# A change to a kernel

A Trainium2 kernel in raw Bass. Each change is traced through the code before it is run; then its result is given, and at the end why.

## The inputs

From the reference program:

~~~python
D_MODEL = 1024
BATCH = 1
SEQ = 256
DEPTH = 1
GRID_W = 64
CTX_LEN = 256
N_BRANCH = 3
BRANCH_WIDTH = D_MODEL // 2
POOL_WINDOWS = (2, 4, 8, 16)
POOL_GROUPS = len(POOL_WINDOWS)
POOL_GROUP_DIM = BRANCH_WIDTH // POOL_GROUPS
DIFF_HEAD_DIM = 64
DIFF_HEADS = BRANCH_WIDTH // (2 * DIFF_HEAD_DIM)
DIFF_V_DIM = 2 * DIFF_HEAD_DIM
DIFF_QK_WIDTH = DIFF_HEADS * 2 * DIFF_HEAD_DIM
DIFF_V_WIDTH = DIFF_HEADS * DIFF_V_DIM
ROPE_AXIS_FREQS = DIFF_HEAD_DIM // 4
ROPE_THETA = 10000.0
Q_BLOCK = 128
RWKV_HEAD = 64
RWKV_HEADS = BRANCH_WIDTH // RWKV_HEAD
RWKV_WIDTH = RWKV_HEADS * RWKV_HEAD
DECAY_LORA = 64
AAA_LORA = 64
GATE_LORA = 128
RWKV_SPLITS = (RWKV_WIDTH, RWKV_WIDTH, RWKV_WIDTH, 2 * DECAY_LORA, 2 * AAA_LORA, GATE_LORA)
RWKV_IN = 3 * RWKV_WIDTH + 2 * DECAY_LORA + 2 * AAA_LORA + GATE_LORA
IN_SPLITS = (BRANCH_WIDTH, DIFF_QK_WIDTH, DIFF_QK_WIDTH, DIFF_V_WIDTH, RWKV_IN, N_BRANCH * D_MODEL)
N_GROUPS = 4
EXPERTS_PER_GROUP = 8
TOP_K = 2
N_MOD = 6
def setup_inputs(seed=0):
    out = dict(first_inputs(seed))
    for name, value in second_inputs(seed + 1).items():
        if name != "x":
            out[name + "_2"] = value
    return out
def setup_inputs(seed=0):
    import zlib
    import numpy as np
    out = dict(_drawn_inputs(seed))
    spreads = {}
    factors = {'norm1_g': 2.801,
     'pool_scale': 2.903,
     'q_norm_g': 6.383,
     'k_norm_g': 5.819,
     'lambda_qk': 8.0,
     'subln_g': 4.424,
     'decay_w2': 4.473,
     'aaa_a2': 3.102,
     'k_k': 3.183,
     'gn_w': 6.814,
     'gn_b': 7.977,
     'mla_q_norm_2': 8.0,
     'mla_kv_norm_2': 8.0,
     'na_rel_bias_2': 28.394,
     'swa_sinks_2': 56.404}
    for name, (base, spread) in spreads.items():
        noise = np.random.default_rng([zlib.crc32(name.encode()), seed]).standard_normal(out[name].shape)
        drawn = base * np.exp(spread * noise) if base else spread * noise
        out[name] = jnp.asarray(drawn.astype(out[name].dtype))
    for name, factor in factors.items():
        out[name] = (out[name] * factor).astype(out[name].dtype)
    return out
~~~

## The kernel

This version passes the check below. Parts that the changes do not touch are left out, as marked.

~~~python
import math
from contextlib import ExitStack
import numpy as np
import concourse.bass as bass
from concourse import mybir
F32 = mybir.dt.float32
U32 = mybir.dt.uint32
I32 = mybir.dt.int32
ALU = mybir.AluOpType
ACT = mybir.ActivationFunctionType
AX = mybir.AxisListType.X
P = 128
# ... lines 13 to 23 left out
CH = 64
NCH = T // CH
NE, NG, EPG = 32, 4, 8
# ... lines 27 to 63 left out
def constants():
# ... lines 65 to 72 left out
    c["restart"] = np.tile((np.arange(T) % CH != 0).astype(np.float32), (P, 1))
# ... lines 74 to 76 left out
    for d in range(2):
        before = a < b if d == 0 else a > b
        upto = a <= b if d == 0 else a >= b
        after = a > b if d == 0 else a < b
        own = np.arange(P)[:, None] // 64 == d
        stack.append(np.concatenate([np.where(own, before & bd, before), upto], 1))
        diag.append(np.concatenate([after & bd, before & ~bd], 1))
# ... lines 84 to 94 left out
    for w in POOL_WINDOWS:
        lo = np.clip(np.arange(SEQ) - w // 2, 0, SEQ - 1)
        hi = np.clip(np.arange(SEQ) + w // 2 - 1, 0, SEQ - 1)
        cnt.append(1.0 / (hi - lo + 1))
# ... lines 99 to 151 left out
class Side:
    def __init__(self, nc, eng, name, full, back, chain, reads, named):
        self.nc, self.eng, self.name = nc, eng, name
        self.full, self.back, self.chain = full, back, chain
        self.reads, self.named = reads, named
# ... lines 157 to 160 left out
        if self.it is None or key not in self.step:
            return value
        return value + self.it * self.step[key]
    def take(self):
        bank, n = self.reads[self.n_read]
        self.n_read += 1
        self.eng.wait_ge(self.full, self.at("full", n))
        return bank
    def gives(self, ins):
        ins.then_inc(self.back, 1)
        self.n_back += 1
        self.eng.wait_ge(self.back, self.at("back_" + self.name, self.n_back))
    def given(self, ins):
        ins.then_inc(self.back, 1)
        self.n_back += 1
# ... lines 176 to 184 left out
def build(nc, dram, out):
    with ExitStack() as ctx:
# ... lines 187 to 217 left out
        banks = [ctx.enter_context(nc.psum_tensor(f"bank{i}", [P, 512], F32)) for i in range(8)]
# ... lines 219 to 235 left out
        full, chain = S("product_complete"), {n: S(f"{n}_step") for n in ("act", "dve")}
# ... lines 237 to 248 left out
        reads = {"act": [], "dve": []}
        tile_free = []
        act_s = Side(nc, nc.scalar, "act", full, back["act"], chain["act"], reads["act"], S)
        dve_s = Side(nc, nc.vector, "dve", full, back["dve"], chain["dve"], reads["dve"], S)
# ... lines 253 to 282 left out
        SC = {}
        for hh, (stack, power, seed) in enumerate(((15360, 20736, 23808), (16384, 21760, 24064))):
            SC[hh] = dict(
                SK=region(stack, 1024, "p (d j n) -> p d j n", d=2, j=4),
                MA=region(power, 512, "p (j n) -> p j n", j=4),
                Ad=region(power + 512, 256, "p (j n) -> p j n", j=4),
                Bo=region(power + 768, 256, "p (j n) -> p j n", j=4),
                Pt=region(seed, 256, "p (j n) -> p j n", j=4),
# ... lines 291 to 294 left out
        HALVES = (slice(0, 64), slice(64, 128))
# ... lines 296 to 298 left out
        def decay_of(step):
            c = chunks(step)
            at = small[:, c[0]:c[0] + 1]
            return bass.AP(at.tensor, at.offset, [at.ap[0], (4 * NCH + c[1] - c[0], 2), (NCH, 4), (0, 64)])
# ... lines 303 to 327 left out
        before, item_row = region(4936, NE), region(4968, SPARE + 1)
# ... lines 329 to 385 left out
        def keys_at(x):
            lo, hi = (512 * (x - 1), 4096 + 512 * (x - 1)) if x else (19456, 19968)
            at = region(lo, 1)
            return [bass.AP(at.tensor, at.offset + CH * z, [at.ap[0], (hi - lo, 2), (2 * CH, NCH // 2), (1, CH)]) for z in range(2)]
        def rate_and_key(x):
            return keys_at(x) if x < 4 else keys_at(x)[::-1]
        def key_pair(x, c):
            lo, hi = (512 * (x - 1), 4096 + 512 * (x - 1)) if x else (19456, 19968)
            return region((lo if c < NCH // 2 else hi) + 2 * CH * (c % (NCH // 2)), 2 * CH)
# ... lines 395 to 404 left out
        HALF = HALVES
        def diff_pairs():
            out = []
            for h in range(4):
                for qt in range(2):
                    qs = slice(qt * P, (qt + 1) * P)
                    out.append(pair(len(out), ATT, [(q_in[r, h, qs], k_in[r, h, :]) for r in HALF], T,
                                    [lambda x, h=h: v_in[:, x, h * P:(h + 1) * P]], w1a[:, h, qs], comb=True))
            return out
        def behind_zeros(part):
            return bass.AP(no_bias.tensor, no_bias.offset, [no_bias.ap[0], (part.offset - no_bias.offset, 2), (1, SEQ)])
        def even_pairs():
# ... lines 417 to 419 left out
            for hp in range(4):
                for i in range(4):
                    nk, qs = T if i >= 2 else CTX, slice(i * P, (i + 1) * P)
                    out.append(pair(len(out), base, [(qf[0:96, h, qs], kf[0:96, h, 0:nk]) for h in (2 * hp, 2 * hp + 1)],
                                    nk, heads(mv, hp), osb[:, hp, qs]))
            for hp in range(4):
                for i in range(4):
                    nk, qs = T if i >= 2 else CTX, slice(i * P, (i + 1) * P)
                    bias = [behind_zeros(nab[:, h, (i - 2) * SEQ:(i - 1) * SEQ]) for h in (2 * hp, 2 * hp + 1)] if i >= 2 else None
                    out.append(pair(len(out), base, [(naq[r, hp, qs], nak[r, hp, 0:nk]) for r in HALF],
# ... lines 430 to 432 left out
        def swa_pairs():
            out = []
            for j in range(8):
                for qt in range(2):
                    qs = slice(qt * P, (qt + 1) * P)
                    band = swa_c[:, qt * T:(qt + 1) * T].rearrange("p (s t) -> p s t", s=2)
                    out.append(pair(len(out), ATT2, [(oq[r, j, qs], okk[r, :]) for r in HALF], T,
# ... lines 440 to 457 left out
        def _(pe):
            st = {"n": 0, "rr": 0, "unit": 0, "loop": None, "banks": 8, "full": full, "back": back, "ring": ring_full, "free": tile_free}
            gave = {"act": 0, "dve": 0}
            last_user = [None] * 8
# ... lines 462 to 467 left out
            def job(reader, own=False):
                b = 7 if own else st["rr"] % st["banks"]
                st["rr"] += not own
                if last_user[b] is not None:
                    who, n = last_user[b]
                    pe.wait_ge(st["back"][who], at("back_" + who, n))
                return b, reader
            def done(j, last):
                b, reader = j
                last.then_inc(st["full"], 1)
                st["n"] += 1
                gave[reader] += 1
                last_user[b] = (reader, gave[reader])
                reads[reader].append((banks[b], st["n"]))
# ... lines 482 to 485 left out
            def unit(n=1):
# ... lines 487 to 492 left out
                if o + n == UPT:
                    st["free"].append(st["n"] + 1)
# ... lines 495 to 498 left out
            def mm(o, l, r, start, stop, **kw):
                return nc.tensor.matmul(o, l, r, start=start, stop=stop, **kw)
            def phase(k):
                if st["n"]:
                    pe.wait_ge(full, st["n"])
# ... lines 504 to 510 left out
            def modulation(g):
# ... lines 512 to 523 left out
                if k < KD - 1:
                    last.then_inc(full, 1)
# ... lines 526 to 578 left out
            def project(m_tiles, cols, reader, normed=None):
                n = cols.stop - cols.start
                for m in range(m_tiles):
                    j = job(reader)
# ... lines 583 to 621 left out
            def project_tok(reader, src=A, between=lambda i: None):
                w = [unit(4) for _ in range(KD)]
                st["free"][-2] = st["free"][-1] = st["n"] + 4
                for i in range(4):
                    j = job(reader)
# ... lines 627 to 630 left out
            def attention(name, pairs, between=lambda u: None):
# ... lines 632 to 634 left out
                for u in range(n + 3):
                    if u < n:
                        it = pairs[u]
                        js = [job("act"), job("act")]
                        last = [None, None]
                        for c in range(0, it["nk"], SEQ):
                            for x in range(2):
                                l, r = it["qk"][x]
                                last[x] = mm(banks[js[x][0]][:, c:c + SEQ], l, r[:, c:c + SEQ], True, True)
                        for x in range(2):
                            done(js[x], last[x])
                        scored[name].append(([reads["act"][-2], reads["act"][-1]], gave["act"]))
# ... lines 647 to 675 left out
            def turned_out(m):
# ... lines 677 to 684 left out
                marks.setdefault("turned_out", []).append((banks[j[0]], st["n"]))
            def ffn_down(n, name):
# ... lines 687 to 692 left out
                for m in range(KD // 2):
                    js = [None] * 7
                    for part, ks in enumerate(DOWN):
                        w = unit(UPT)
                        final = part == len(DOWN) - 1
# ... lines 698 to 701 left out
                        for x, (l, r, weights, tokens) in enumerate((
                                (lambda k: a(0, 0, k), x11, 0, 0), (lambda k: a(0, 1, k), x21, 0, 0), (s4, x22, 3, 0),
                                (s2, t2, 1, 2), (s3, t3, 2, 3), (s1, t1, 1, 1), (lambda k: a(1, 1, k), t4, 0, 4))):
                            if part == 0:
                                js[x] = job("dve")
                            if weights:
                                pe.wait_ge(S("weights_summed_" + name), 3 * tile + weights)
                            if tokens and m == 0:
                                pe.wait_ge(S("hidden_summed_" + name), 4 * part + tokens)
                            for k in ks:
                                last = mm(banks[js[x][0]][:, 0:q], l(k - ks[0]), r(k), k == 0, k == FH - 1)
                            if final:
                                done(js[x], last)
                        if not final:
                            last.then_inc(full, 1)
                            st["n"] += 1
                        marks["down_" + name].append(st["n"])
# ... lines 719 to 803 left out
            for x in range(8):
# ... lines 805 to 809 left out
                rooted.append(gave["act"])
# ... lines 811 to 818 left out
                if x >= 4:
# ... lines 820 to 824 left out
                    keys_rooted.append(gave["act"])
# ... lines 826 to 842 left out
            for part, (wname, src) in enumerate((("w2", u_w), ("a2", u_a))):
                for jt in range(4):
                    js = [job("act"), job("act")]
                    for d in range(2):
                        last = mm(banks[js[d][0]][:, :], sw1[wname][64 * d:64 * d + 64, jt * P:(jt + 1) * P],
                                  src[64 * d:64 * d + 64, :], True, True)
                        done(js[d], last)
                    marks["lora"][part, jt] = gave["act"]
                    second_slab(AT_LORA + 4 * part + jt)
            for jt in range(4):
                j = job("act")
                last = mm(banks[j[0]][:, 0:SEQ], sw1["g2"][:, jt * P:(jt + 1) * P], u_g, True, True)
                done(j, last)
            branch = [lambda k: pool_out[:, k, :], lambda k: att_out[:, k, :], lambda k: rwo[:, k, :]]
            marks["gated"] = {}
            def gated(m, n):
                j = job("act")
                for k in range(KD):
                    last = mm(banks[j[0]][:, 0:SEQ], unit(), A[:, k, LAT], k == 0, k == KD - 1)
                done(j, last)
                marks["gated"][m, n] = gave["act"]
                j = job("dve")
                for k in range(JT):
                    if n == 2 and m == 0:
                        pe.wait_ge(S("rwkv_out"), k + 1)
                    last = mm(banks[j[0]][:, 0:SEQ], unit(), branch[n](k), k == 0, k == JT - 1)
                done(j, last)
            pe.wait_ge(back["dve"], pooled)
            pe.wait_ge(S("heads_normed"), 4)
            for what, of in BEHIND:
                if what == "mods":
                    for g in of:
                        modulation(g)
                else:
                    for m in of:
                        gated(m, 0)
                        if m == EARLY - 2:
                            modulation_out()
                        gated(m, 1)
            phase(1)
            st["banks"] = 8
            def quad(o, l, r, start=True, stop=True):
                for hh in range(2):
                    h = slice(64 * hh, 64 * hh + 64)
                    last = mm(o[h], l[h], r[h], start, stop)
                return last
            def ar(d, jt, c):
                x = 4 * d + jt
                return ARL[:, x, c - 4, :] if c >= NCH // 2 else ARC[:, x, c, :]
            def stacks(step):
                two = 128 if step >= NCH // 2 else 64
                for d in range(2):
                    js = [job("dve"), job("dve")]
                    c = chunks(step)[d]
                    for jt in range(4):
                        both = key_pair(4 * d + jt, c)
                        for part in (d, 1 - d):
                            for hh, h in enumerate(HALVES):
                                b = banks[js[hh][0]][:, :].rearrange("p (j n) -> p j n", j=4)
                                ins = mm(b[HALVES[part], jt, 0:two], both[h, CH * part:CH * part + CH],
# ... lines 903 to 908 stand in the diff
                cs = chunks(step)
                tk = lambda c: slice(c * CH, (c + 1) * CH)
                ready = {}
                for d in range(2):
                    j = job("act")
                    for jt in range(4):
                        last = nc.tensor.transpose(banks[j[0]][:, jt * P:(jt + 1) * P], key_pair(4 * d + jt, cs[d]), ident)
                    done(j, last)
                for hh, h in enumerate(HALVES):
                    j = job("dve")
                    b = banks[j[0]][:, 0:256].rearrange("p (j n) -> p j n", j=4)
                    for jt in range(4):
                        for d in range(2):
                            last = mm(b[HALVES[d], jt, :], ar(d, jt, cs[d])[h, 0:64], key_pair(4 * d + jt, cs[d])[h, CH * d:CH * d + CH], True, True)
                    done(j, last)
                for first in ([cs[1]] if cs[0] == cs[1] + 1 else [cs[0] - 1, cs[1]]):
                    j = job("act")
                    for jt in range(4):
                        last = nc.tensor.transpose(banks[j[0]][:, jt * P:(jt + 1) * P],
                                                   region(17408 + 512 * jt + CH * first, 2 * CH), ident)
                    done(j, last)
                values = gave["act"]
                squared, seeded, keyed, mixed = {}, {}, {}, {}
                across = gave["dve"]
                if step not in AHEAD:
                    stacks(step)
                for level in range(5):
                    for hh in range(2):
                        w = SC[hh]
                        if level == 0:
                            pe.wait_ge(back["dve"], across - 1 + hh)
                            if step not in AHEAD:
                                pe.wait_ge(S("stack_in"), 2 * (step - AHEAD.stop) + hh + 1)
                        else:
                            pe.wait_ge(back["act"], squared[hh])
                        if level == 1:
# ... lines 945 to 950 stand in the diff
                            for jt in range(4):
                                last = quad(b[:, jt, :], w["MA"][:, jt, 64:128], w["Pt"][:, jt, :])
                            done(j, last)
                            seeded[hh] = gave["dve"]
                        if level < 4:
                            j = job("act")
                            b = banks[j[0]][:, :].rearrange("p (j n) -> p j n", j=4)
                            for jt in range(4):
                                for d, g in enumerate(HALVES):
                                    mk = w["SK"][g, d, jt, 0:64] if level == 0 else w["MA"][g, jt, 0:64]
                                    ak = w["Ad"][g, jt, :] if level == 0 else w["MA"][g, jt, 64:128]
                                    if level < 3:
                                        mm(b[g, jt, 0:64], ak, mk, True, True)
                                    last = mm(b[g, jt, 64:128], mk, ak, True, True)
                            done(j, last)
                            squared[hh] = gave["act"]
                    if level == 3 and step:
                        for hh, h in enumerate(HALVES):
                            pe.wait_ge(S("state_ready"), step)
                            pe.wait_ge(back["act"], keyed[hh])
                            j = job("dve")
                            b = banks[j[0]][:, 0:256].rearrange("p (j n) -> p j n", j=4)
                            for jt in range(4):
                                for d in range(2):
                                    last = mm(b[HALVES[d], jt, :], ar(d, jt, cs[d])[h, 0:64], wkv[h, d, jt, :], True, True)
                            done(j, last)
                    if level == 0:
                        pe.wait_ge(back["act"], values)
                        for hh in range(2):
                            j = job("act")
                            b = banks[j[0]][:, 0:256].rearrange("p (j n) -> p j n", j=4)
                            for jt in range(4):
                                for d in range(2):
                                    k = HALVES[1 - d]
                                    last = mm(b[HALVES[d], jt, :], SC[hh]["SK"][k, d, jt, 0:64], UV[d][k, jt, hh, :], True, True)
                            done(j, last)
                            keyed[hh] = gave["act"]
                by_unit = lambda j: banks[j[0]][:, :].rearrange("p (d j n) -> p d j n", d=2, j=4)
                by_tile = lambda j: banks[j[0]][:, 0:256].rearrange("p (j n) -> p j n", j=4)
                near, far, solved = {}, {}, {}
                for hh in range(2):
                    w = SC[hh]
                    pe.wait_ge(back["dve"], seeded[hh])
                    pe.wait_ge(back["act"], keyed[hh])
                    near[hh] = job("act")
                    for jt in range(4):
                        last = quad(by_tile(near[hh])[:, jt, :], w["Pt"][:, jt, :], w["X"][:, jt, :], jt == 0, jt == 3)
                    done(near[hh], last)
                    mixed[hh] = gave["act"]
                for hh in range(2):
                    w = SC[hh]
                    pe.wait_ge(back["act"], mixed[hh])
                    far[hh] = job("act")
                    for jt in range(4):
                        last = quad(by_tile(far[hh])[:, jt, :], w["Bo"][:, jt, :], w["MA"][:, jt, 0:64])
                    done(far[hh], last)
                    mixed[hh] = gave["act"]
                for hh in range(2):
                    w = SC[hh]
                    pe.wait_ge(back["act"], mixed[hh])
                    for jt in range(4):
                        for g in HALVES:
                            last = mm(by_tile(near[hh])[g, jt, :], w["Pt"][g, jt, :], w["MA"][g, jt, 64:128], False, True,
# ... lines 1014 to 1016 left out
                each = [(d, jt, hh, h) for d in range(2) for jt in range(4) for hh, h in enumerate(HALVES)]
# ... lines 1018 to 1031 left out
                if lat:
                    for d, jt, hh, h in each:
                        last = mm(y[h, d, jt, :], SC[hh]["SK"][:, d, jt, 64:128], UV[d][:, jt, hh, :], False, d + jt == 4)
# ... lines 1035 to 1068 left out
            js = [job("dve"), job("dve")]
            for k in range(KD):
                normed_in("n2", k, False, True)
                for i in range(2):
                    last = mm(banks[js[i][0]][:, 0:36], A[:, k, CTX + i * P:CTX + (i + 1) * P],
                              sw1["router"][:, k * 36:(k + 1) * 36], k == 0, k == KD - 1)
                    if k == KD - 1:
                        done(js[i], last)
# ... lines 1077 to 1107 left out
            def two_experts(reader, src, tiles):
                j = job(reader)
                for t in range(tiles):
# ... lines 1111 to 1116 left out
                    if t < tiles - 1:
                        last.then_inc(st["full"], 1)
# ... lines 1119 to 1188 left out
            st.update(n=PER["n"], unit=BODY * UPT, rr=0, full=full_x, back=back_x, ring=ring_x, free=free_x)
            gave.update(act=PER["act"], dve=PER["dve"])
            for x, who in enumerate(ORDER):
                last_user[x % 8] = (who, ORDER[:x + 1].count(who))
# ... lines 1193 to 1216 left out
            last_user[:] = [None] * 8
# ... lines 1218 to 1310 left out
            for x in range(9):
                project(1, slice(0, T) if x == 8 else LAT, "act", "n5" if x == 0 else None)
                copied.append(gave["act"])
# ... lines 1314 to 1336 left out
        def _(act):
# ... lines 1338 to 1344 left out
            def norm(name, sq, cols, after=None, halves=False, pairs=None):
# ... lines 1346 to 1349 left out
                for k in range(KD):
                    if halves:
                        act.wait_ge(back["dve"], marks[after]["dve"] + k // 2 + 1)
                        a.signals(f(sq[:, k, LAT], H[:, k, LAT], ACT.Square), "squared_" + name)
                        continue
# ... lines 1355 to 1360 left out
                a.gives(f(rs_t[:, 0:n // 4], b[:, 0:n // 4], ACT.Sqrt, bias=eps_c[:, 0:1], scale=1.0 / D))
            def modulate(name, cols, shift):
                late = name == "n1"
                for k in range(KD):
                    if cols.start != 0 and k % 2:
                        continue
# ... lines 1367 to 1370 left out
                    if late and k % 2:
                        continue
# ... lines 1373 to 1379 left out
            def copies(n, dst, scale=1.0):
                for x in range(n):
                    b = a.take()
                    o = dst(x)
                    a.given(f(o, view(b, o), ACT.Copy, scale=scale))
# ... lines 1385 to 1390 left out
            def attention(name, pairs, between=lambda u: None):
                n = len(pairs)
                for u in range(n + 2):
# ... lines 1394 to 1403 left out
                    if 0 <= u - 2 < n:
                        it = pairs[u - 2]
                        for x in range(len(it["pv"])):
                            b = a.take()
                            a.given(f(it["t"][x][:, 0:it["nk"]], b[:, 0:it["nk"]], ACT.Copy))
# ... lines 1409 to 1413 left out
            def modulation(x):
                if x % KD == KD - 1:
                    b = a.take()
                    a.given(f(rs_t[:, :], b[:, :], ACT.Copy))
# ... lines 1418 to 1431 left out
            for x in range(8):
# ... lines 1433 to 1439 left out
                a.gives(f(rs2[:, x % 2, 0:n], b[:, 0:n], ACT.Sqrt, bias=eps_c[:, 2:3] if x < 4 else eps_c[:, 0:1],
# ... lines 1441 to 1455 left out
                b = a.take()
                a.given(f(gate_at(m, n), b[:, 0:SEQ], ACT.Tanh, scale=0.5))
            act.wait_ge(S("lam_dots"), 1)
            f(small[:, LM + 2:LM + 4], small[:, LM:LM + 2], ACT.Exp).then_inc(S("lam_exp"), 1)
            attention("diff", diff_pairs(), second_slab)
            second_slab(AT_NORM - 1)
            act.wait_ge(S("diff_evac"), 1)
            for h in range(4):
                a.signals(f(w1b[:, h, :], w1a[:, h, :], ACT.Square), "diff_sq")
            for h in range(4):
                b = a.take()
                a.given(f(dstd[:, h, :], b[:, 0:SEQ], ACT.Sqrt, bias=eps_c[:, 0:1], scale=1.0 / P))
            act.wait_ge(S("shifted"), 1)
            a.signals(f(u_w, u_w, ACT.Tanh), "lora_in")
            a.signals(f(u_g, u_g, ACT.Sigmoid), "lora_in")
            for h in range(4):
                second_slab(AT_NORM + h)
            for part, (dst, bias) in enumerate(((LW, "w0"), (AG, "a0"))):
                for jt in range(4):
                    for x in (jt, 4 + jt):
                        if part == 1 and x in (4, 5):
                            act.wait_ge(S("heads_normed"), 2 * (x - 3))
                        b = a.take()
                        a.given(f(dst[:, x, :], b[:, :], ACT.Sigmoid, bias=Q(bias, x)))
                    second_slab(AT_LORA + 4 * part + jt)
            for jt in range(4):
                b = a.take()
                a.given(f(g_out[:, jt, :], b[:, 0:SEQ], ACT.Copy))
            def early(lo, hi):
                for i in range(lo, hi):
                    gated(i // 2, i % 2)
                    if i in (3, 7):
                        modulation(LEFT[-KD - 1] if i == 3 else LEFT[-1])
            early(0, TAKEN[0])
            for x in range(8):
                act.wait_ge(S("cumulated"), x + 1)
                f(dch[:, x, :], tots[:, x, :], ACT.Exp, scale=LOG_DECAY)
                f(e1, cumt, ACT.Exp, scale=LOG_DECAY)
                f(e2, e4, ACT.Exp, scale=LOG_DECAY)
                a.signals(f(e3, cumt, ACT.Exp, scale=-LOG_DECAY), "exps")
                early(TAKEN[x], TAKEN[x + 1])
            barrier(a, "", 1)
            for step in range(NCH):
                cs = chunks(step)
                for d in range(2):
                    b = a.take()
                    a.given(f(BK[d], b[:, :].rearrange("p (j n) -> p j n", j=4), ACT.Copy))
                turned_values = lambda: a.take()[:, :].rearrange("p (j h n) -> p j h n", j=4, h=2)
                b = turned_values()
                ins = f(UV[0][HALVES[1]], b[HALVES[1]], ACT.Copy)
                if cs[0] != cs[1] + 1:
                    a.given(ins)
                    b = turned_values()
# ... lines 1509 to 1514 stand in the diff
                    if level == 0:
                        for hh in range(2):
                            b = a.take()[:, 0:256].rearrange("p (j n) -> p j n", j=4)
                            a.given(f(SC[hh]["X"], b, ACT.Copy))
                for part in range(2):
                    for hh in range(2):
                        b = a.take()[:, 0:256].rearrange("p (j n) -> p j n", j=4)
                        a.given(f(SC[hh]["MA"][:, :, 64 * part:64 * part + 64], b, ACT.Copy))
                for hh in range(2):
                    b = a.take()[:, 0:256].rearrange("p (j n) -> p j n", j=4)
                    f(UV[0][HALVES[0], :, hh, :], b[HALVES[0]], ACT.Copy)
                    a.given(f(UV[1][HALVES[1], :, hh, :], b[HALVES[1]], ACT.Copy))
                if step in (4, 5):
                    b = a.take()[:, :].rearrange("p (d j n) -> p d j n", d=2, j=4)
                    f(ysum[:, cs[0] - 4, :, :], b[:, 0, :, :], ACT.Copy)
                    a.given(f(ysum[:, cs[1] - 4, :, :], b[:, 1, :, :], ACT.Copy))
            gated(EARLY, 0)
            act.dma_start(xtok2, dram["xin2"]).then_inc(S("x2_in"), 16)
            act.wait_ge(S("y_var"), 1)
            a.signals(f(small[:, GNC:GNC + 16], small[:, GNC:GNC + 16], ACT.Sqrt, bias=eps_c[:, 1:2], scale=1.0 / 64),
                      "y_std")
            gated(EARLY, 1)
            for n in range(2):
                gated(EARLY + 1, n)
            for m in range(KD):
                gated(m, 2)
            norm("n2", sq_m, LAT, after="res_n2")
            modulate("n2", LAT, mod1[:, 48:64])
            for k2 in range(4):
                b = a.take()
                a.given(f(H[:, 2 * k2:2 * k2 + 2, 0:CTX], b[:, :].rearrange("p (k t) -> p k t", k=2), ACT.Copy))
            f(small[:, LM + 6:LM + 7], eps_c[:, 0:1], ACT.Exp)
            for half in range(2):
                for i in range(2):
                    b = a.take()
                    a.given(f(tok2[:, i, half * 512:(half + 1) * 512], b[:, :], ACT.Copy))
                if half == 0:
                    act.wait_ge(S("group_max"), 1)
                    for i in range(2):
                        ins = f(r8[:, 180 + 4 * i:184 + 4 * i], logit[:, i, 0:4], ACT.Exp, bias=r8[:, 168 + i:169 + i],
                                accum_out=r8[:, 170 + i:171 + i])
                    ins.then_inc(S("group_exp"), 1)
            act.wait_ge(S("top_two"), 1)
            f(r8[:, 174:176], r8[:, 172:174], ACT.Exp).then_inc(S("top_exp"), 1)
            act.dma_start(sw[:, 0:SW2_W], dram["sw2"]).then_inc(S("small_in"), 16)
            for half in range(2):
                b = a.take()
                a.given(f(hte[:, half * 512:(half + 1) * 512], b[:, :], ACT.Copy))
            b = a.take()
            a.given(f(sgl, b[:, :], ACT.Silu))
            for k in range(0, DENSE, 2):
                b = a.take()
                a.given(f(A[:, k, :], b[:, :], ACT.Copy))
            b = a.take()
            a.given(f(actT, b[:, :], ACT.Copy))
            b = a.take()
            a.given(f(yex[:, 0:512], b[:, :], ACT.Copy))
            b = a.take()
            a.given(f(hte[:, 512:1024], b[:, :], ACT.Copy))
            n_rounds = rounds(act)
            outer = a.n_back
            a.full, a.back, a.n_back = full_x, back_x["act"], PER["act"]
            with nc.scalar.Fori(0, n_rounds) as it:
                a.it, a.step = it, {"full": PER["n"], "back_act": PER["act"], "back_dve": PER["dve"]}
# ... lines 1579 to 1581 left out
                a.given(f(actT, b[:, :], ACT.Copy))
                b = a.take()
                a.given(f(hte[:, 512:1024], b[:, :], ACT.Copy))
                b = a.take()
                a.given(f(yex[:, 0:512], b[:, :], ACT.Copy))
            a.it = None
            a.full, a.back, a.n_back = full, back["act"], outer
# ... lines 1589 to 1597 left out
            for x in range(2):
                b = a.take()
                a.gives(f(mla_rk if x else rs_t[:, :], b[:, :], ACT.Sqrt, bias=eps_c[:, 0:1],
                          scale=1.0 / (256 if x == 0 else 128)))
            copies(3, lambda i: nav[:, 1 + i, :])
            for h in range(0, 8, 2):
                b = a.take()
                a.given(f(qf[0:96, h, :], b[0:96, :], ACT.Copy, scale=96 ** -0.5))
            copies(1, lambda j: pair_first[0], 64 ** -0.5)
            for h in range(8):
                b = a.take()
                a.given(f(kf[0:64, h, :], b[0:64, :], ACT.Copy))
            copies(1, lambda j: pair_first[1], 64 ** -0.5)
            copies(1, lambda j: pair_first[0])
            for i in range(4):
                b = a.take()
                a.given(f(mv[:, i, :], b[:, :], ACT.Copy))
# ... lines 1615 to 1621 left out
            def ffn(n, name):
                q = n // 2
                for m in range(FT):
                    z = fbufs[n][m % 2]
                    b = a.take()
                    a.given(f(z[:, 7, :], b[:, 0:q], ACT.Copy))
# ... lines 1628 to 1643 left out
            for m in range(KD // 2):
                b, n = marks["turned_out"][m]
                act.wait_ge(full, n)
# ... lines 1647 to 1653 left out
            for i in range(2):
                f(res[:, i, 0:512].rearrange("p (m c) -> p m c", m=2), A[:, 4 * i:4 * i + 2, 0:CTX], ACT.Copy,
# ... lines 1656 to 1661 left out
        def _(dve):
# ... lines 1663 to 1681 left out
            def norm(name, cols, m, part, g=None):
                n = cols.stop - cols.start
                late = name == "n1"
                def coefficients():
                    sc = m[:, 16 * part:16 * part + 16]
# ... lines 1687 to 1696 left out
                if late:
                    for k in range(KD):
                        ins = tt(A[:, k, cols], H[:, k, cols], spread[:, 0:n], MUL)
                    v.gives(ins)
# ... lines 1701 to 1708 left out
                for k in range(KD + 1):
# ... lines 1710 to 1717 left out
                    if y < 0 or not both and y % 2 == 0:
                        continue
# ... lines 1720 to 1727 left out
                    else:
                        at = 16 * (part - 1) + c
                        ins = ts(z, z, coef[:, c:c + 1], m[:, at:at + 1], MUL, ADD)
                    ins.then_inc(S(("normed_ctx_" if both else "normed_odd_") + name), 1)
            def attention(name, pairs, between=lambda u: None):
                n = len(pairs)
                for u in range(n + 4):
# ... lines 1735 to 1739 left out
                    if u < n:
# ... lines 1741 to 1745 left out
                        for x, (b, count) in enumerate(scored[name][u][0]):
                            dve.wait_ge(full, count)
# ... lines 1748 to 1776 left out
            def rotate(dst, cos, sin, tmp, name=None, rows=slice(0, P)):
# ... lines 1778 to 1780 left out
                v.gives(tt(tmp, b, sin, MUL))
# ... lines 1782 to 1830 left out
            def shift(m):
# ... lines 1832 to 1844 left out
                v.gives(stt(out=ds[:, :, 0:SEQ - 1], in0=ss[:, :, 1:SEQ], scalar=Q("mu1", m),
# ... lines 1846 to 1878 left out
            def gated(m, n):
# ... lines 1880 to 1883 left out
                if n == 0:
                    v.gives(ins)
                else:
                    v.gives(ins)
# ... lines 1888 to 1913 left out
            for x in range(8):
# ... lines 1915 to 1918 left out
                v.does(V.tensor_copy(tots[:, x, :], c3[:, :, CH - 1]))
                if d == 0:
                    ins = tt(e4, cumt, lw, SUB)
                else:
                    v.does(tt(l3, tots[:, x, :].unsqueeze(2).broadcast_to((P, NCH, CH)), c3, SUB))
# ... lines 1924 to 1938 left out
                v.does(tt(key, by_half(lw), by_half(e3), MUL))
                early(TAKEN[x], TAKEN[x + 1])
            for jt in range(4):
                v.does(V.tensor_copy(rk_t[:, jt, :], RKs[:, jt, :]))
            barrier(v, "", 1)
            bc = lambda mk: mk.unsqueeze(1).broadcast_to((mk.shape[0], 4, mk.shape[1]))
            j4 = lambda b, n=512: b[:, 0:n].rearrange("p (j n) -> p j n", j=4)
            def masked(d, hh, b, lo, hi):
                return tt(SC[hh]["SK"][:, d, :, lo:hi], j4(b)[:, :, lo:hi], bc(C("stack")[:, d * P + lo:d * P + hi]), MUL)
            def crossing(d, hh, b):
                g = HALVES[d]
                return tt(SC[hh]["Bo"][g], j4(b)[g, :, 0:64], bc(C("diag")[g, 64:128]), MUL)
            def stacks(step):
                held = []
                for d in range(2):
                    for hh in range(2):
                        b = v.take()
                        if step in AHEAD:
                            masked(d, hh, b, 0, 64 if step < NCH // 2 else 128)
                            v.given(crossing(d, hh, b))
                        else:
                            ins = masked(d, hh, b, 0, 64)
                            if d == 1:
                                ins.then_inc(S("stack_in"), 1)
                            held.append((d, hh, b))
                return held
            held = stacks(0)
            for step in range(NCH):
                cs = chunks(step)
                for hh in range(2):
                    b = v.take()
                    v.given(tt(SC[hh]["Ad"], j4(b, 256), bc(C("diag")[:, 0:64]), MUL))
                masks = v.n_back
                if step not in AHEAD:
                    held = stacks(step)
                for d, hh, b in held[0:2]:
                    masked(d, hh, b, 64, 128)
                    v.given(crossing(d, hh, b))
                if step in AHEAD:
                    dve.wait_ge(back["dve"], masks)
                else:
                    dve.wait_ge(S("stack_in"), 2 * (step - AHEAD.stop) + 2)
                for hh in range(2):
                    for d, g in enumerate(HALVES):
                        ins = tt(SC[hh]["Pt"][g], SC[hh]["SK"][g, d, :, 0:64], bc(id2[g]), ADD)
                    ins.then_inc(S("seed_in"), 1)
                for d, hh, b in held[2:4]:
                    masked(d, hh, b, 64, 128)
                    v.given(crossing(d, hh, b))
                if step:
                    dve.wait_ge(back["dve"], summed)
                    tt(wkv, wkv, decay_of(step - 1), MUL).then_inc(S("state_ready"), 1)
                dve.wait_ge(S("seed_in"), 2 * step + 2)
# ... lines 1992 to 1998 stand in the diff
                            v.given(tt(SC[hh]["X"], SC[hh]["X"], j4(b, 256), ADD))
                if step < NCH // 2:
                    held = stacks(step + 1)
                if step < NCH - 1:
                    b = v.take()[:, :].rearrange("p (d j n) -> p d j n", d=2, j=4)
                    if step:
                        dve.wait_ge(S("state_ready"), step)
                        v.given(tt(wkv, wkv, b, ADD))
                    else:
                        v.given(V.tensor_copy(wkv, b))
                    summed = v.n_back
                if step >= 6:
                    b = v.take()[:, :].rearrange("p (d j n) -> p d j n", d=2, j=4)
                    dve.wait_ge(back["act"], marks["y"])
                    for d in range(2):
                        y = ysum[:, cs[d] - 4, :, :]
                        ins = tt(y, y, b[:, d, :, :], ADD)
                    v.gives(ins)
            y16 = sw[:, 0:1024].rearrange("p (x n) -> p x n", x=16)
            mean, var = small[:, GNC + 16:GNC + 32], small[:, GNC:GNC + 16]
            b16 = lambda z: z.unsqueeze(2).broadcast_to((P, 16, 64))
            v.does(V.tensor_reduce(mean, y16, AX, ADD))
            v.does(ts(mean, mean, 1.0 / 64, None, MUL))
            v.does(tt(y16, y16, b16(mean), SUB))
            v.does(tt(ysq, y16, y16, MUL))
            v.signals(V.tensor_reduce(var, ysq, AX, ADD), "y_var")
            gated(EARLY, 0)
            dve.wait_ge(S("y_std"), 1)
            v.does(V.reciprocal(var, var))
            v.signals(tt(y16, y16, b16(var), MUL), "y_normed")
            gated(EARLY, 1)
            for half in range(2):
                b = v.take()[:, :].rearrange("p (j t) -> p j t", j=2)
                for x in range(2):
                    jt = 2 * half + x
                    ins = ts(rwo[:, jt, :], b[:, x, :], Q("gn_w", jt), Q("gn_b", jt), MUL, ADD)
                v.gives(ins)
            for jt in range(4):
                b = v.take()
                v.gives(tt(bon[:, 0:SEQ], b[:, 0:SEQ], u_v[:, jt, LAT], MUL))
                v.does(tt(rwo[:, jt, :], rwo[:, jt, :], bon[:, 0:SEQ], ADD))
                v.signals(tt(rwo[:, jt, :], rwo[:, jt, :], g_out[:, jt, :], MUL), "rwkv_out")
            for n in range(2):
                gated(EARLY + 1, n)
            for m in range(KD):
                gated(m, 2)
            def residual(m, part, cols, x=None):
                n = cols.stop - cols.start
                for k in range(KD):
                    b = v.take()
                    if cols.start == 0:
                        c = 16 * part + 2 * k
                        stt(out=H[:, k, 0:CTX], in0=b[:, 0:CTX], scalar=m[:, c + 1:c + 2], in1=H[:, k, 0:CTX],
# ... lines 2052 to 2054 left out
                    else:
                        c = 16 * part + 2 * k
# ... lines 2057 to 2063 left out
            part = r8[:, 56:120].rearrange("p (i e g) -> p i e g", i=2, e=EPG)
# ... lines 2065 to 2074 left out
            for i in range(2):
                b = v.take()
                v.gives(V.tensor_copy(logit[:, i, :], b[:, 0:36]))
# ... lines 2078 to 2085 left out
            v.does(tt(part, logit[:, :, 4:36].rearrange("p i (g e) -> p i e g", g=NG),
                      oh.unsqueeze(2).broadcast_to((P, 2, EPG, NG)), MUL))
            v.does(V.tensor_reduce(le8, part, AX, ADD))
# ... lines 2089 to 2110 left out
            v.gives(V.tensor_copy(lcol[0:NE, 0:1], b[0:NE, 64:65]))
            v.does(ts(p32, p32, -1.0, None, ADD))
            def chosen(pair, to, weighted):
                for i in range(2):
                    for x in range(2):
                        c = slice(SLOTS * x, SLOTS * (x + 1))
                        at = bass.ds(pair * 2 + x, 1)
# ... lines 2118 to 2133 left out
            v.gives(ts(lcol[:, 5:6], b[:, 34:35], 1.0, None, MAX))
# ... lines 2135 to 2165 left out
            v.gives(V.tensor_copy(gateT[0:NE, :], b[0:NE, SEQ:2 * SEQ]))
# ... lines 2167 to 2181 left out
            v.gives(V.tensor_copy(item_expert[0:1, :], b[0:1, 4 * n:5 * n]))
            v.does(V.tensor_copy(lane(lane_start[0:1, :].unsqueeze(1))[:, 0, :], item_row[0:1, :]))
            v.signals(V.memset(small[:, LM + 5:LM + 6], 0.0), "spare_listed")
            def lanes_at(pair):
                return [dve.value_load(lane_start[0:1, bass.ds(pair * 2 + x, 1)], min_val=0, max_val=ROUTES)
                        for x in range(2)]
            def lanes_filled(starts):
                for x in range(2):
                    row = At[:, bass.ds(starts[x], (DENSE - 1) * T + SLOTS)]
                    rows = bass.AP(row.tensor, row.offset, [row.ap[0], (T, DENSE), (1, SLOTS)],
# ... lines 2192 to 2207 left out
            v.full, v.back, v.n_back = full_x, back_x["dve"], PER["dve"]
# ... lines 2209 to 2213 left out
            with nc.vector.Fori(0, n_rounds) as it:
                v.it, v.step = it, {"full": PER["n"], "back_act": PER["act"], "back_dve": PER["dve"]}
                now, then = (dve.value_load(order[0:1, bass.ds(it + x, 1)], min_val=1, max_val=FIRST + SPARE)
# ... lines 2217 to 2231 left out
            v.full, v.back, v.n_back = full, back["dve"], outer
# ... lines 2233 to 2245 left out
            def weights_summed(name, m, part):
# ... lines 2247 to 2250 left out
                if part == 0:
# ... lines 2252 to 2258 left out
            def pair_outputs(m):
# ... lines 2260 to 2266 left out
                v.gives(plus(u2, b[:, CTX:T], u1))
# ... lines 2268 to 2272 left out
                v.gives(plus(c22, b[:, CTX:T], u3))
# ... lines 2274 to 2284 left out
            v.gives(V.tensor_copy(krt, b[:, :]))
# ... lines 2286 to 2335 left out
            def add_pair(n, name, m, mod):
# ... lines 2337 to 2344 left out
                v.gives(V.tensor_copy(u1, got()))
                v.gives(tt(u2, u1, got(), ADD))
                v.gives(tt(u6, u1, got(), ADD))
# ... lines 2348 to 2350 left out
                v.gives(tt(u6, u6, b, ADD))
                v.gives(tt(u4, u3, got(), ADD))
                b = got()
                v.does(tt(u6, u6, b, ADD))
                v.gives(tt(u3, u4, b, ADD))
                add(0, 1, u6)
                add(1, 1, u3)
                v.gives(tt(u1, u4, got(), SUB))
# ... lines 2359 to 2366 left out
            def down(n, name, mod):
# ... lines 2368 to 2370 left out
                for d in range(KD // 2 * parts):
                    if d < parts:
                        hidden_summed(n, name, DOWN[d])
                    if d + 1 < KD // 2 * parts:
                        if d > 0:
                            dve.wait_ge(full, done[d - 1])
# ... lines 2377 to 2382 left out
            def ffn(n, name, normed, mod):
# ... lines 2384 to 2396 left out
                for m in range(FT):
# ... lines 2398 to 2402 left out
                    v.gives(tt(z[:, 0:5:4, :], p1, two(b), ADD))
# ... lines 2404 to 2407 left out
                    v.gives(tt(z[:, 3, :], z[:, 5, :], b[:, q:n], ADD))
# ... lines 2409 to 2411 left out
                    v.gives(tt(z[:, 2, :], z[:, 5, :], b[:, q:n], SUB))
# ... lines 2413 to 2436 left out
        def _(sp):
# ... lines 2438 to 2442 left out
            def straight(lo, hi):
                for t in range(lo, hi):
                    if t >= RING:
                        sp.wait_ge(full, tile_free[t - RING])
# ... lines 2447 to 2456 left out
            for t in range(PRE - RING, PRE):
                sp.wait_ge(full, tile_free[t])
                first_round(t % RING)
            def again(i, before, tile):
                sp.wait_ge(full_x, before * PER["n"] + (free_x[i] - PER["n"]))
                sp.dma_start(slots_x[i], w[bass.ds(tile, 1)].rearrange("a p n -> (a p) n")).then_inc(ring_x[i], 16)
            for i in range(BODY):
                sp.wait_ge(full, free_first[i])
# ... lines 2465 to 2471 left out
            with nc.sync.Fori(0, n_spare) as it:
                expert = sp.value_load(item_expert[0:1, bass.ds(it, 1)], min_val=0, max_val=NE - 1)
# ... lines 2474 to 2487 left out
def pack(inputs):
# ... lines 2489 to 2517 left out
    def ffn(l):
# ... lines 2519 to 2523 left out
        for m in range(KD // 2):
            for ks in DOWN:
                tile = np.zeros((2, 2, 4, P, P), np.float32)
                tile[:, :, 0:len(ks)] = dn[2 * m:2 * m + 2, :, ks.start:ks.stop]
                out.append(tile.reshape(UPT, P, P))
# ... lines 2529 to 2589 left out
~~~

## The check

Each version is built for the chip and then run in the instruction-level simulator with its race detector on. The run must end, and the outputs must be finite and agree with the reference within bounds. A version can fail by a data race, a semaphore race, a deadlock, NaN or inf, wrong values, a read of memory that it has not written, or a refusal by the build. The simulator fills memory that was never written with NaN and refuses most reads of bytes that still belong to an earlier tile.

## Change 1, to the kernel above

~~~diff
--- before.py
+++ after.py
@@ -903,6 +903,9 @@
                                          ar(d, jt, c)[h, 0:two], True, True)
                                 if jt == 3 and part == 1 - d:
                                     done(js[hh], ins)
+            def power_and_seed(hh, g, jt):
+                power, seed = SC[hh]["MA"][g, jt, 0:64], SC[hh]["Pt"][g, jt, :]
+                return bass.AP(power.tensor, power.offset, [power.ap[0], (seed.offset - power.offset, 2), (1, CH)])
             stacks(0)
             for step in range(NCH):
                 lat = step >= NCH // 2
@@ -945,6 +948,21 @@
                             pe.wait_ge(S("seed_in"), 2 * step + hh + 1)
                         elif level > 1:
                             pe.wait_ge(back["dve"], seeded[hh])
+                        if level in (1, 2):
+                            js = [job("act"), job("act")]
+                            b = banks[js[0][0]][:, :].rearrange("p (j x n) -> p j x n", j=4, x=2)
+                            ba = banks[js[1][0]][:, 0:256].rearrange("p (j n) -> p j n", j=4)
+                            for jt in range(4):
+                                for g in HALVES:
+                                    last = mm(b[g, jt, :, :], w["MA"][g, jt, 64:128], power_and_seed(hh, g, jt), True, True)
+                                    lower = mm(ba[g, jt, :], w["MA"][g, jt, 0:64], w["MA"][g, jt, 64:128], True, True)
+                            done(js[0], last)
+                            gave["dve"] += 1
+                            reads["dve"].append((banks[js[0][0]], st["n"]))
+                            seeded[hh] = gave["dve"]
+                            done(js[1], lower)
+                            squared[hh] = gave["act"]
+                            continue
                         if level > 0:
                             j = job("dve")
                             b = banks[j[0]][:, 0:256].rearrange("p (j n) -> p j n", j=4)
@@ -1509,6 +1527,11 @@
                 a.given(f(UV[1][HALVES[0]], b[HALVES[0]], ACT.Copy))
                 for level in range(4):
                     for hh in range(2):
+                        if level in (1, 2):
+                            for part in range(2):
+                                b = a.take()[:, 0:512 >> part].rearrange("p (j n) -> p j n", j=4)
+                                a.given(f(SC[hh]["MA"][:, :, 64 * part:64 * part + 64], b[:, :, 0:64], ACT.Copy))
+                            continue
                         b = a.take()[:, :].rearrange("p (j n) -> p j n", j=4)
                         lo = 0 if level < 3 else 64
                         a.given(f(SC[hh]["MA"][:, :, lo:128], b[:, :, lo:128], ACT.Copy))
@@ -1992,7 +2015,7 @@
                 for level in range(1, 5):
                     for hh in range(2):
                         b = v.take()
-                        v.gives(tt(SC[hh]["Pt"], SC[hh]["Pt"], j4(b, 256), ADD))
+                        v.gives(tt(SC[hh]["Pt"], SC[hh]["Pt"], j4(b)[:, :, 64:128] if level < 3 else j4(b, 256), ADD))
                     if level == 3 and step:
                         for hh in range(2):
                             b = v.take()
~~~

### Trace

**Step 1. The hunks, in order.**
- Hunk 1 adds `power_and_seed(hh, g, jt)`, a two-block access pattern over `MA[g, jt, 0:64]` and `Pt[g, jt, :]`.
- Hunk 2 (PE, levels 1 and 2) takes two "act" jobs, with banks `js[0]` and `js[1]`. A doubled product goes to the first and a lower product to the second. It appends a second reader, "dve", for `js[0]`, bumps `gave["dve"]`, and sets `seeded` and `squared`.
- Hunk 3 (ACT, levels 1 and 2) makes two takes: columns 0:64 of `js[0]` go to `MA[..., 0:64]`, and `js[1]` goes to `MA[..., 64:128]`.
- Hunk 4 (DVE, levels 1 and 2) reads columns 64:128 of each 128-column group in `js[0]` and adds them to `Pt`.

**Step 2. Is the combined operand legal and inside its tensor?** For hh=0, `MA` starts at 20736 with 128 columns per jt, and `Pt` starts at 23808 with 64 per jt. The block step is 3072 at jt=0 and 3072 − 64·3 = 2880 at jt=3. For hh=1, 24064 − 21760 = 2304, down to 2112. All steps are positive and fit 16 bits, and both blocks lie in the row that `region` views. Dim 0 is `power.ap[0]`, so partitions come from dim 0 alone. The moving shape is [64, 2, 64] and the output `b[g, jt, :, :]` is [64, 2, 64]. A bank holds 4·2·64 = 512 fp32, exactly 2 KiB. The body of `region` is left out, but its use in `key_pair` and `keys_at` has the same form.

**Step 3. Are the products the same as before?** The old power product was `mm(b[g, jt, 0:64], ak, mk)` with `ak = MA[..., 64:128]` and `mk = MA[..., 0:64]`. The new stationary operand is `MA[g, jt, 64:128]` and its first moving block is `MA[g, jt, 0:64]`, so they match. The second block gives `MA[64:128].T @ Pt`, which is the old `quad` result per half. The lower product `mm(ba, MA[0:64], MA[64:128])` equals the old `mm(.., mk, ak)`. Every product is a single matmul with start True, so cleared written-bits lose nothing: nothing accumulates. The values are right if the order holds.

**Step 4. Do the counts agree?** Let `st["n"]` be N before level 1, hh=0.
- `done(js[0], last)` gives N+1, and an act read (`js[0]`, N+1) is recorded.
- The dve read is recorded as (`js[0]`, N+1).
- `done(js[1], lower)` gives N+2, with act read (`js[1]`, N+2).

ACT takes twice and gives twice; DVE takes once and gives once. `seeded[0]` is the incremented dve count and `squared[0]` the second act count. For hh=1 these become N+3 and N+4. Level 2 repeats the pattern, and level 3 returns to the old form with one dve and one act job. No count is lost, and no wait exceeds its increments. Nothing circular appears either: PE at level 2 waits for `squared` and `seeded`, and both come from work whose products are already issued.

**Step 5. Can a bank be overwritten while DVE still reads it?** `done(js[0], ...)` records only ("act", n) in `last_user`, so the ring does not protect the DVE read. With eight banks, numbered from the first job of level 1, level 1 uses 0,1 and 2,3, and level 2 uses 4,5 and 6,7. Level 3, hh=0 takes bank 0, after `pe.wait_ge(back["dve"], seeded[hh])` on the level-2 count, which exceeds the level-1 count. Level 3, hh=1 takes bank 2 after the same kind of wait. The `if level == 3 and step` jobs take 4 and 5, and bank 4's DVE read is covered by `seeded[0]` of level 2. Bank 6 is taken at level 3 or later, after hh=1's level-3 wait on level-2 `seeded[1]`. That `seeded` wait closes the reuse question on every path.

**Step 6. Does each ACT write to `MA` come after the last PE read of those bytes?** The loop issues, for each (jt, g), first `last` and then `lower`. The final pair is jt=3, g=HALVES[1]:
- `last` reads `MA[g,3,64:128]`, `MA[g,3,0:64]` and `Pt[g,3]`.
- `lower` reads `w["MA"][g, jt, 0:64]` as stationary and `MA[g,3,64:128]` as moving.

`done(js[0], last)` attaches the `full` increment to N+1 to `last`, and `lower` stands behind `last` in the queue. ACT's part 0 does `take()`, that is `wait_ge(full, N+1)`, and then writes `MA[:, :, 0:64]` over all partitions and all four jt. That range includes `MA[64:128, 3, 0:64]`, which the final `lower` reads. Could some other wait hold ACT back? Between the take and the copy there is none; N+2, the increment on `lower`, is awaited only in part 1, after the part-0 copy. The Trainium skill's TensorE page says matmuls complete in program order, which puts `lower` after `last` and so does not place its read before N+1. The PE stream's own issue order does not bind ACT. This is an unordered write against a read, at level 1, hh=0, step 0, and again at each of the other three places per step.

**Step 7. The other two writes.** Part 1 writes `MA[..., 64:128]` after N+2, the completion of `lower`, by which time all PE reads have ended. DVE writes `Pt` after N+1, and `lower` does not read `Pt`. Both are ordered. The old form was ordered because its single `done` sat on the final product of the squaring job.

**Step 8. Do ACT and DVE meet in one bank?** Both wait for `full` ≥ N+1. ACT then reads columns 0:64 of each group of bank `js[0]`, and DVE reads columns 64:128 of each group, both on all 128 partitions. Nothing orders one against the other: the DVE branch has no wait on `back["act"]`, and ACT none on `back["dve"]`. The Trainium skill's PSUM page counts two different engines in one bank × quadrant as a collision, reads against reads and disjoint columns included. So a PSUM conflict is a second instance of the same class, whether or not the detector reports pairs of reads.

**Step 9. DVE operands.** `j4(b)[:, :, 64:128]` has shape [128, 4, 64], matching `Pt`. There is one PSUM input and one SBUF input, and the output is in SBUF, so it is legal.

**Step 10. Weighing.** Shapes, arithmetic, counts and bank reuse hold. The ACT overwrite of `MA[..., 0:64]` against the trailing `lower` matmul is unordered on every schedule, because the semaphore sits one matmul too early. The shared-bank reads add a conflict at the same spot. Wrong values could follow in time, but the race detector would meet the missing order first. The forecast is a data race in the first step of the recurrence.

Verdict before the run: it fails with a data race (chance of passing: 4 in 100).

### Result

The version failed with a data race.

~~~text
PsumBankConflict: PSUM bank conflict (core 0): Activation READ(bank0) and the earlier DVE READ(bank0) both use PSUM bank 0, partitions 0-31, and nothing orders them: the earlier instruction is DVE instruction #397 and engine Activation is only synchronized with DVE instructions through #394.
Prior Instruction I-12605 : DVE TensorTensor wait:S[product_complete]>=241 out=[dt.float32@arena_set+23808:[[25344, 128], [1, 256]]] in=[dt.float32@arena_set+23808:[[25344, 128], [1, 256]], dt.float32@bank0_set+64:[[512, 128], [128, 4], [1, 64]]] op=AluOpType.add  update:S[dve_gave_back]++1
Current Instruction I-10135 : ACT Activation wait:S[product_complete]>=241 out=[dt.float32@arena_set+20736:[[25344, 128], [128, 4], [1, 64]]] in=[dt.float32@bank0_set:[[512, 128], [128, 4], [1, 64]], 0, 1, 0] func=ActivationFunctionType.Copy  update:S[act_gave_back]++1
~~~

## Trying a fix

Step 8 found this: the `PsumBankConflict` on bank 0 is ACT's part-0 copy against DVE's `Pt` add, both waiting only for `product_complete` ≥ 241. Step 6's overwrite of `MA[..., 0:64]` under `lower` is also open. The repair here is to order both, for each half and level.

~~~diff
--- before.py
+++ after.py
@@ -961,4 +961,5 @@
                             reads["dve"].append((banks[js[0][0]], st["n"]))
                             seeded[hh] = gave["dve"]
+                            marks.setdefault("doubled", {})[step, level, hh] = gave["dve"]
                             done(js[1], lower)
                             squared[hh] = gave["act"]
@@ -1529,6 +1530,8 @@
                     for hh in range(2):
                         if level in (1, 2):
+                            both = [a.take(), a.take()]
+                            act.wait_ge(back["dve"], marks["doubled"][step, level, hh])
                             for part in range(2):
-                                b = a.take()[:, 0:512 >> part].rearrange("p (j n) -> p j n", j=4)
+                                b = both[part][:, 0:512 >> part].rearrange("p (j n) -> p j n", j=4)
                                 a.given(f(SC[hh]["MA"][:, :, 64 * part:64 * part + 64], b[:, :, 0:64], ACT.Copy))
                             continue
~~~

Taking both banks before either copy puts the writes to `MA` behind `lower`. The wait on DVE's recorded count puts ACT's read of the shared bank after DVE's, so the ACT count in `last_user` now covers both readers. The add needs only products already issued, so no cycle appears. Job, take and give counts are unchanged. The remaining risk is a later fault that the first one hid, or a left-out line that disturbs `marks`. Chance of passing: 87 in 100.

The patched version passed the check.

The pass confirms that the two patched places together satisfy the check; the patched version was not run on a chip. The patch cures both: ACT reads the shared bank after DVE, and writes `MA` after the final `lower`. It gives up the overlap of the two reads, and part 0's copy before `lower` ends. The combined product stays. The early second `take` was not tested alone, so no run proves it needed.

## Why change 1 failed

The deciding rule is the Trainium skill's PSUM page: two engines may not access one bank and quadrant at once, reads and disjoint columns included. Before the change, `done(j, last)` gave each of these banks one reader, and the squaring job's increment sat on its final product. A chip would be exposed too: the page measured overlapping reads by two engines raising `PSUM_COLLISION` and returning mostly wrong data. This kernel on a chip: not run.

The trace in hindsight. Step 8 holds the reported cause; the trace ranked it second, behind step 6. The message does not name step 6's pair, so its detection is unproved, though the race follows from the code. The patched version lacks it, because both `take` calls now stand before the first write to `MA`.

The result settles step 8's doubt whether the detector reports two reads: it does. The offsets, counts and bank numbers of steps 2, 4 and 5 recount correctly. Step 2 rested on the left-out body of `region`. "In the first step of the recurrence" in step 10 is likely, since the message names no step.

To carry over. When a change packs two results into one PSUM bank, check, for each 32-partition quadrant of the bank, that all readers are one engine or ordered by a wait, even for reads of disjoint columns. Check also that the completion increment a reader waits for sits on the last matmul that reads any operand the reader will overwrite, or after it on a later matmul or a drain, not on a bare trailing nop.
